# A change to a kernel

A Trainium2 kernel in raw Bass. Each change is traced through the code before it is run; then its result is given, and at the end why.

## The inputs

From the reference program:

~~~python
D_MODEL = 1024
BATCH = 1
SEQ = 512
DEPTH = 2
N_MIXERS = 2
N_HEADS = 16
HEAD_DIM = D_MODEL // N_HEADS
ATTN_WIDTH = N_HEADS * HEAD_DIM
Q_BLOCK = 128
CONV_WIDTH = D_MODEL
CONV_TAPS = 3
PLE_DIM = 256
N_ATTN_LAYERS = (DEPTH + 1) // 2
N_CONV_LAYERS = DEPTH // 2
ATTN_IN_COLS = 4 * ATTN_WIDTH + N_HEADS
CONV_IN_COLS = 4 * CONV_WIDTH
RMS_EPS = 1e-6
kernel_name = "fox_shortconv_interleaved_hybrid"
_drawn_inputs = setup_inputs
def setup_inputs(seed: int = 0) -> dict:
    key = jax.random.key(seed)
    ks = jax.random.split(key, 16)
    f32 = jnp.float32
    d = D_MODEL
    x = jax.random.normal(ks[0], (BATCH, SEQ, d), f32)
    p = jax.random.normal(ks[1], (DEPTH, BATCH, SEQ, PLE_DIM), f32)
    attn_w_in = jax.random.normal(ks[2], (N_ATTN_LAYERS, d, ATTN_IN_COLS), f32) * d ** -0.5
    attn_b_f = jax.random.uniform(ks[3], (N_ATTN_LAYERS, N_HEADS), f32, 1.0, 4.0)
    attn_w_out = jax.random.normal(ks[4], (N_ATTN_LAYERS, ATTN_WIDTH, d), f32) * ATTN_WIDTH ** -0.5
    conv_w_in = jax.random.normal(ks[5], (N_CONV_LAYERS, d, CONV_IN_COLS), f32) * d ** -0.5
    conv_kernel = jax.random.normal(ks[6], (N_CONV_LAYERS, CONV_TAPS, CONV_WIDTH), f32) * CONV_TAPS ** -0.5
    conv_w_out = jax.random.normal(ks[7], (N_CONV_LAYERS, CONV_WIDTH, d), f32) * CONV_WIDTH ** -0.5
    norm_pre = 1.0 + 0.05 * jax.random.normal(ks[8], (DEPTH, d), f32)
    norm_post = 1.0 + 0.05 * jax.random.normal(ks[9], (DEPTH, d), f32)
    pe_norm = 1.0 + 0.05 * jax.random.normal(ks[10], (DEPTH, d), f32)
    pe_w_gate = jax.random.normal(ks[11], (DEPTH, d, d), f32) * d ** -0.5
    pe_w_proj = jax.random.normal(ks[12], (DEPTH, PLE_DIM, d), f32) * PLE_DIM ** -0.5
    return {"x": x, "p": p,
            "attn_w_in": attn_w_in, "attn_b_f": attn_b_f, "attn_w_out": attn_w_out,
            "conv_w_in": conv_w_in, "conv_kernel": conv_kernel, "conv_w_out": conv_w_out,
            "norm_pre": norm_pre, "norm_post": norm_post,
            "pe_norm": pe_norm, "pe_w_gate": pe_w_gate, "pe_w_proj": pe_w_proj}
def setup_inputs(seed=0):
    import zlib
    import numpy as np
    out = dict(_drawn_inputs(seed))
    spreads = {}
    factors = {'pe_norm': 5.23}
    for name, (base, spread) in spreads.items():
        noise = np.random.default_rng([zlib.crc32(name.encode()), seed]).standard_normal(out[name].shape)
        drawn = base * np.exp(spread * noise) if base else spread * noise
        out[name] = __import__('jax').numpy.asarray(drawn.astype(out[name].dtype))
    for name, factor in factors.items():
        out[name] = (out[name] * factor).astype(out[name].dtype)
    return out
~~~

## The kernel

This version passes the check below. Parts that the changes do not touch are left out, as marked.

~~~python
from contextlib import ExitStack
import numpy as np
import concourse.bass as bass
from concourse import mybir
F32 = mybir.dt.float32
F32R = mybir.dt.float32r
ALU = mybir.AluOpType
ACT = mybir.ActivationFunctionType
P = 128
SEQ = 512
D = 1024
KT = D // P
TT = SEQ // P
HEADS = 16
DH = D // HEADS
PAIRS = HEADS // 2
PLE = 256
PLE_KT = PLE // P
TAPS = 3
EPS = 1e-6
MASKED = -1e30
RING = 4
RAW = 2
LOGIT_BUFS = 4
PT_STEP = (TT - 1) * P
PLE_STEPS = KT // 2
WIDE = 2
STEP_QKVZ = 0
TAIL_STEPS = 2 * (KT - 1) + PLE_STEPS
STEP_OUT = [STEP_QKVZ + 4 * PAIRS, STEP_QKVZ + 4 * PAIRS + TAIL_STEPS + 4 * KT]
STEP_PLE = [s + KT - 1 for s in STEP_OUT]
STEP_GATE = [s + PLE_STEPS for s in STEP_PLE]
STEP_CONV = STEP_OUT[0] + TAIL_STEPS
SLOT_QKVZ = 0
SLOT_OUT = [SLOT_QKVZ + 4 * PAIRS, SLOT_QKVZ + 4 * PAIRS + 6 * KT]
SLOT_GATE = [s + KT for s in SLOT_OUT]
SLOT_CONV = SLOT_GATE[0] + KT
SLOTS = SLOT_GATE[1] + KT
PLE_AFTER = [6, 8]
F_PART = 32
TR_BANKS = 3
SUM_IN_PSUM = 3
USE_V = 0
USE_T = -8
ACT_H = [0, 3 * KT]
ACT_U = [KT, 4 * KT]
ACT_G = [2 * KT, 5 * KT]
SCORE_AT = {0: 0, 1: 1, 2: 2, 3: 3, 6: 4, 7: 5, 8: 6, 9: 7}
TRANSPOSE_AT = {3: 0, 4: 1, 5: 2, 6: 3, 9: 4, 10: 5, 11: 6, 12: 7}
PV_AT = {8: 0, 13: 1}
SUM_AT = {9: 0, 14: 1}
WEIGHTS_AT = 2
V_AT = 14
GROUPS = 16
PLE_COPY_AT = {1: [0], 2: [1], 3: [3]}
PLE_COPY_BEHIND = {2: [2]}
P_AT = 4
NORM_AFTER = KT - 3
SQUARES_AT = {0: [0], 2: [1], 4: [2], 6: [3]}
SUMS_AT = {4: [1], 6: [2], 7: [3, 4, 5, 6, 7]}
SQUARE_BANKS = 4
TURN_0_WEIGHTS = {5: [0], 8: [1], 14: [2, 3]}
WARM = 11
LO_TILES = 2
def wait(eng, sem, count):
    if not isinstance(count, int) or count > 0:
        eng.wait_ge(sem, count)
def stream(slot):
    return slot + sum(slot > s + after for s in SLOT_OUT for after in PLE_AFTER)
def ple_stream(l, k):
    return stream(SLOT_OUT[l] + PLE_AFTER[k]) + 1
def tile_step(first, m):
    return first + m - (m > WIDE)
def trunk(nc, xT_in, pT_in, weights, f_in, b_f_in, pre_in, post_in, pe_in, taps_in, outT):
    negc_dram = nc.dram_tensor("negc_scratch", [HEADS, SEQ], F32).ap()
    ctx = ExitStack()
    with ctx:
        def sb(name, shape, dt=F32, at=ctx):
            return at.enter_context(nc.sbuf_tensor(name, shape, dt))
        def sem(name):
            return ctx.enter_context(nc.semaphore(name))
        xT = sb("xT", [P, KT, SEQ])
        act_hi = [sb(f"act{i}_hi", [P, KT, SEQ], F32R) for i in range(2)]
        act_lo = [sb(f"act{i}_lo", [P, KT, SEQ], F32R) for i in range(2)]
        w_raw = [sb(f"w_raw{i}", [P, KT, P]) for i in range(RAW)]
        w_hi = [sb(f"w_hi{i}", [P, KT, P], F32R) for i in range(RING)]
        w_lo = [sb(f"w_lo{i}", [P, KT, P], F32R) for i in range(RING)]
        ident = sb("ident", [P, P])
# ... lines 89 to 154 left out
        ps_pj = [ctx.enter_context(nc.psum_tensor(f"ps_pj{i}", [P, SEQ], F32)) for i in range(2)]
        ps_sc = [ctx.enter_context(nc.psum_tensor(f"ps_sc{i}", [P, SEQ], F32)) for i in range(2)]
        ps_tr = [ctx.enter_context(nc.psum_tensor(f"ps_tr{i}", [P, SEQ], F32)) for i in range(TR_BANKS)]
        ps_o = ctx.enter_context(nc.psum_tensor("ps_o", [P, SEQ], F32))
# ... lines 159 to 169 left out
        pj_done = sem("pj_done")
# ... lines 171 to 191 left out
        q_hi_done = sem("q_hi_done")
        q_lo_done = sem("q_lo_done")
        k_hi_done = sem("k_hi_done")
        qk_ready = sem("qk_ready")
        v_hi_done = sem("v_hi_done")
        z_tanh_done = sem("z_tanh_done")
# ... lines 198 to 219 left out
        g_scaled = sem("g_scaled")
        x_new = sem("x_new")
        v_self = sem("v_self")
        g_tanh = sem("g_tanh")
# ... lines 224 to 228 left out
        def count(c, per, m0, jj):
            return c + per * m0 + 2 * per * jj
        def halved(c, per, m0, jj):
            return (c + per * m0) // 2 + per * jj
        def tr_uses(c, m0, jj):
            return c // TR_BANKS + 9 // TR_BANKS * (m0 + 2 * jj)
        def last_step(slot):
            for l in range(2):
                for first_slot, first in ((SLOT_OUT[l], STEP_OUT[l]), (SLOT_GATE[l], STEP_GATE[l])):
                    m = slot - first_slot
                    if 0 <= m < KT:
                        return tile_step(first, m - (m == WIDE))
            return slot + (TAIL_STEPS - 2 * KT) * (slot >= SLOT_CONV)
        def parts(l, m):
            n = 2 if l == 1 and m == KT - 1 else 1
            return [slice(i * SEQ // n, (i + 1) * SEQ // n) for i in range(n)]
        def causal(pt, i):
            part = pt[:, i * P:i * P + PT_STEP * (i + 1)]
            return part.rearrange("p (k c) -> p k c", c=PT_STEP)[:, :, 0:P]
        @block.sync
        def _(sp):
            def load_slot(slot, place):
                wait(sp, w_ready, slot - RAW + 1)
                src = weights[bass.ds(slot, 1), :, :].rearrange("o p (k c) -> p (o k) c", c=P)
                sp.dma_start(w_raw[place % RAW][:], src).then_inc(w_loaded[place % RAW], 16)
            def load_bias(a, h):
                wait(sp, logit_ready, 8 * a - 8 + 4 * h + 4)
                for i in range(TT):
                    n = (i + 1) * P
                    row = negc_dram[bass.ds(2 * a + h, 1), 0:n]
                    sp.dma_start(bias[h][:, i, 0:n], row.to_broadcast([P, n])).then_inc(bias_loaded[h], 16)
            for k in range(KT):
                sp.dma_start(xT[:, k, :], xT_in[k]).then_inc(x_loaded[k], 16)
                if k == 0:
                    sp.dma_start(g_pre[:], pre_in).then_inc(g_loaded[0], 16)
                    sp.dma_start(f_raw[:], f_in).then_inc(f_loaded, 16)
                    load_slot(0, 0)
            load_slot(1, 1)
            sp.dma_start(b_f[:], b_f_in).then_inc(g_loaded[1], 16)
            load_slot(2, 2)
            load_slot(3, 3)
            sp.wait_ge(f_chain, 1)
            sp.dma_start(negc_dram, f_negc[:]).then_inc(negc_stored, 16)
            sp.wait_ge(negc_stored, 16)
            load_bias(0, 1)
            load_slot(4, 4)
            load_slot(5, 5)
            load_slot(6, 6)
            sp.dma_start(g_post[:], post_in).then_inc(g_loaded[2], 16)
            sp.dma_start(g_pe[:], pe_in).then_inc(g_loaded[3], 16)
            sp.dma_start(taps[:], taps_in).then_inc(g_loaded[4], 16)
            for slot in range(7, 10):
                load_slot(slot, slot)
            def turn(m):
                load_bias(m, 0)
                load_slot(6 + 4 * m, 6)
                load_slot(7 + 4 * m, 7)
                load_bias(m, 1)
                load_slot(8 + 4 * m, 8)
                load_slot(9 + 4 * m, 9)
            with sp.Fori(1, PAIRS) as m:
                turn(m)
            after = stream(SLOT_CONV) + RAW
            for slot in range(6 + 4 * PAIRS, after):
                load_slot(slot, slot)
                if slot == 7 + 4 * PAIRS:
                    sp.wait_ge(act_ready, ACT_U[0] + KT)
                    sp.dma_start(p_in[:], pT_in[0]).then_inc(p_loaded, 16)
            with sp.Fori(0, KT) as m:
                for j in range(4):
                    load_slot(4 * m + after + j, after + j)
            sp.wait_ge(p_ready, 1)
            sp.dma_start(p_in[:], pT_in[1]).then_inc(p_loaded, 16)
            for slot in range(after + 4 * KT, stream(SLOTS)):
                load_slot(slot, slot)
            for m in range(KT):
                for i, tokens in enumerate(parts(1, m)):
                    sp.wait_ge(x_new, 3 * KT + m + i + 1)
                    sp.dma_start(outT[m, :, tokens], xT[:, m, tokens]).then_inc(stored, 16)
            sp.wait_ge(stored, 16 * (KT + 1))
# ... lines 309 to 321 left out
            def weight_lo(slot, place):
                pool.wait_ge(w_hi_done, slot + stream(place) - place + 1)
                if place in [slot + 4 for slot in SLOT_GATE]:
                    pool.wait_ge(w_ready, stream(place))
                for k in range(0, KT, LO_TILES):
                    tiles = slice(k, k + LO_TILES)
                    last = nc.gpsimd.tensor_tensor(w_lo[place % RING][:, tiles], w_raw[stream(place) % RAW][:, tiles],
                                                   w_hi[place % RING][:, tiles], ALU.subtract)
                last.then_inc(w_ready, 1)
            def mask_rows(a, h):
                pool.wait_ge(bias_loaded[h], 64 * a + 64 * h)
                for i in range(TT):
                    diagonal = bias[h][:, i, i * P:(i + 1) * P]
                    nc.gpsimd.tensor_tensor(diagonal, diagonal, future, ALU.add).then_inc(bias_ready[h], 1)
            def turn(m):
                weight_lo(3 + 4 * m, 3)
                weight_lo(4 + 4 * m, 4)
                mask_rows(m, 0)
                weight_lo(5 + 4 * m, 5)
                weight_lo(6 + 4 * m, 6)
                mask_rows(m, 1)
# ... lines 343 to 355 left out
            def add_square(n):
                if n % KT > 0:
                    pool.wait_ge(sq_ready, n - n // KT)
                    pool.wait_ge(acc_done, n)
                    nc.gpsimd.tensor_tensor(acc[:], acc[:], sq[n % 2][:], ALU.add).then_inc(acc_done, 1)
# ... lines 361 to 372 left out
        def _(act):
            def weight_hi(slot, place):
                position = stream(place)
                act.wait_ge(w_loaded[position % RAW], 16 * (position // RAW + 1) + (16 // RAW) * (slot - place))
                if place >= RING:
                    act.wait_ge(pj_done, last_step(place - RING) + 1 + (slot - place))
                nc.scalar.copy(w_hi[place % RING][:], w_raw[position % RAW][:]).then_inc(w_hi_done, 1)
            def ple_weight_hi(l, k):
                position = ple_stream(l, k)
                act.wait_ge(w_loaded[position % RAW], 16 * (position // RAW + 1))
                nc.scalar.copy(w_ple_hi[:, k], w_raw[position % RAW][:].rearrange("p k c -> p (k c)")
                               ).then_inc(w_hi_done, 1)
            def log_exp_tables():
                nc.scalar.preload_act_table_set("natural_log_exp_and_others")
            def x_square(n):
                out = x_acc if n == 0 else ps_square[(n - 1) % SQUARE_BANKS]
                wait(act, x_sum, n - SQUARE_BANKS)
                nc.scalar.activation(out[:], xT[:, n, :], ACT.Square).then_inc(x_sq_act, 1)
            log_exp_tables()
            act.wait_ge(g_loaded[0], 16)
            for k in range(KT):
                act.wait_ge(x_loaded[k], 16)
                nc.scalar.activation(act_hi[0][:, k, :], xT[:, k, :], ACT.Copy, scale=g_pre[:, 0, k:k + 1]
                                     ).then_inc(act_hi_done, 1)
                if k == 0:
                    act.wait_ge(f_loaded, 16)
                    nc.scalar.copy(f_w[:, :, 0:F_PART], f_raw[:]).then_inc(f_hi_done, 1)
                for n in SQUARES_AT.get(k, []):
                    x_square(n)
            act.wait_ge(w_hi_done, 1)
            weight_hi(1, 1)
            for n in range(4, KT):
                x_square(n)
            def norm_scale(n, out, power=-0.5):
                act.wait_ge(ms_done, n + 1)
                nc.scalar.activation(ln_ms[:], ps_o[:], ACT.Ln, bias=EPS).then_inc(ln_done, 1)
                act.wait_ge(ln_done, n + 1)
                nc.scalar.activation(out, ln_ms[:], ACT.Exp, scale=power).then_inc(rs_ready, 1)
            def acc_round(n):
                act.wait_ge(acc_done, KT * n)
                nc.scalar.copy(acc_hi[:], acc[:]).then_inc(acc_hi_done, 1)
            def norm_keep():
                nc.scalar.activation(rs[:], ln_ms[:], ACT.Exp, scale=-0.5).then_inc(rs_kept, 1)
            act.wait_ge(f_done, 1)
            nc.scalar.copy(f_half[:], ps_sc[0][F_PART:F_PART + HEADS, :]).then_inc(f_half_done, 1)
            norm_scale(0, rs[:])
            weight_hi(2, 2)
            act.wait_ge(g_loaded[1], 16)
            act.wait_ge(f_scaled, 1)
            nc.scalar.activation(f_abs[:], f_x[1][:], ACT.Abs, bias=b_f[:]).then_inc(f_act, 1)
            act.wait_ge(f_act, 1)
            nc.scalar.activation(f_ln[:], f_abs[:], ACT.Exp, scale=-1.0).then_inc(f_act, 1)
            act.wait_ge(f_act, 2)
            nc.scalar.activation(f_ln[:], f_ln[:], ACT.Ln, bias=1.0).then_inc(f_act, 1)
            nc.scalar.preload_act_table(ACT.Tanh)
            def score_exp(u, m0, jj):
                act.wait_ge(logit_ready, count(u + 1 - 8, 8, m0, jj))
                b, n = u % LOGIT_BUFS, (u % TT + 1) * P
                nc.scalar.activation(logit[b][:, 0:n], logit[b][:, 0:n], ACT.Exp, scale=-1.0, bias=nmax[:, b:b + 1],
                                     accum_out=rsum[:, b:b + 1]).then_inc(exp_done, 1)
            def pt_round(u, m0, jj):
                n = USE_T + 9 * m0 + u
                act.wait_ge(tr_done, count(USE_T + u + 1, 9, m0, jj))
                if u % TT == 0:
                    wait(act, pv_done, count(u // TT - 2, 2, m0, jj))
                i = u % TT
                nc.scalar.copy(causal(pt_hi, i), ps_tr[n % TR_BANKS][:, 0:(i + 1) * P].rearrange("p (k c) -> p k c", c=P)
                               ).then_inc(pt_hi_done, 1)
            def head_half(h, m0, jj):
                act.wait_ge(pv_done, count(h - 1, 2, m0, jj))
                wait(act, o_free, count(h + 1 - 4, 2, m0, jj))
                own, other = slice(h * DH, h * DH + DH), slice(DH - h * DH, 2 * DH - h * DH)
                nc.scalar.copy(o_half[own, :], ps_o[other, :]).then_inc(o_half_done, 1)
            def turn(m0, jj, project, attend):
                m = m0 + 2 * jj
                b = m0 % 2
                s = STEP_QKVZ + 4 * m0
                for g in range(GROUPS):
                    if attend and g in TRANSPOSE_AT:
                        pt_round(TRANSPOSE_AT[g], m0, jj)
                    if attend and g in SCORE_AT:
                        score_exp(SCORE_AT[g], m0, jj)
                    if g == 1 and attend:
                        act.wait_ge(pj_free[(s - 1) % 2], halved(STEP_QKVZ - 1, 4, m0, jj) + 1)
                        nc.scalar.activation(z_tanh[:], scaled[1][:], ACT.Tanh, scale=0.5
                                             ).then_inc(z_tanh_done, 1)
                    if g in (4, 5) and project:
                        h = g - 4
                        act.wait_ge(pj_free[s % 2], halved(STEP_QKVZ, 4, m0, jj) + 1)
                        for r in range(2):
                            last = nc.scalar.copy(q_hi[b][h][r * DH:r * DH + DH, :], scaled[0][h * DH:h * DH + DH, :])
                        last.then_inc(q_hi_done, 1)
                    if g == 8 and project:
                        act.wait_ge(pj_free[(s + 1) % 2], halved(STEP_QKVZ + 1, 4, m0, jj) + 1)
                        for h in range(2):
                            own = slice(h * DH, h * DH + DH)
                            last = nc.scalar.copy(k_st[b][h][own, :], scaled[1][own, :])
                        last.then_inc(k_hi_done, 1)
                    if g == WEIGHTS_AT and not project:
                        weight_hi(SLOT_OUT[0] + 3, SLOT_OUT[0] + 3)
                    if g % 4 == WEIGHTS_AT and project and attend:
                        weight_hi(count(3 + g // 4, 4, m0, jj), 3 + 4 * m0 + g // 4)
                    if attend and g in SUM_AT:
                        head_half(SUM_AT[g], m0, jj)
                    if g == V_AT and project:
                        n = USE_V
                        act.wait_ge(tr_done, count(USE_V + 1, 9, m0, jj))
# ... lines 480 to 484 left out
                        last.then_inc(v_hi_done, 1)
                    if not attend:
                        for j in TURN_0_WEIGHTS.get(g, []):
                            weight_hi(3 + j, 3 + j)
                    if attend and g == GROUPS - 1:
                        act.wait_ge(u_ready, m)
                        nc.scalar.copy(act_hi[1][:, bass.ds(m - 1, 1), :], o_u[:].rearrange("p (o c) -> p o c", o=1)
# ... lines 492 to 500 left out
            def square(n, src):
                if n == 2 * KT:
                    act.wait_ge(g_scaled, WIDE + 1)
                    nc.scalar.activation(ps_wide[:], src, ACT.Square).then_inc(acc_done, 1)
                elif n % KT == 0:
                    act.wait_ge(ms_done, n // KT + 1)
                    nc.scalar.activation(acc[:], src, ACT.Square).then_inc(acc_done, 1)
                else:
                    wait(act, acc_done, n - 1)
                    nc.scalar.activation(sq[n % 2][:], src, ACT.Square).then_inc(sq_ready, 1)
            for l in range(2):
                a_g, a_h = act_hi[l], act_hi[1 - l]
                log_exp_tables()
                if l == 1:
                    weight_hi(SLOT_OUT[l] + 3, SLOT_OUT[l] + 3)
                for m in range(KT):
                    s = tile_step(STEP_OUT[l], m)
                    if m == WIDE:
                        act.wait_ge(wide_done, 2 * l + 1)
                        bank = ps_wide
# ... lines 521 to 524 left out
                    if m == 0:
                        act.wait_ge(g_loaded[2], 16)
                    last = nc.scalar.activation(yT[:, m, :], bank[:], ACT.Copy, scale=g_post[:, l, m:m + 1])
                    if m != WIDE:
                        last.then_inc(pj_free[s % 2], 1)
                    if m < KT - 1:
                        weight_hi(SLOT_OUT[l] + m + 4, SLOT_OUT[l] + m + 4)
                    if m + 4 in PLE_AFTER:
                        ple_weight_hi(l, PLE_AFTER.index(m + 4))
                    if m == P_AT:
                        act.wait_ge(p_loaded, 16 * l + 16)
                        nc.scalar.copy(p_hi[:], p_in[:]).then_inc(p_hi_done, 1)
                weight_hi(SLOT_GATE[l] + 3, SLOT_GATE[l] + 3)
                norm_scale(3 * l + 1, ps_o[:])
                act.wait_ge(g_loaded[3], 16)
                def ple_copy(m):
                    s = STEP_PLE[l] + m
                    act.wait_ge(pj_done, s + 1)
                    nc.scalar.copy(pleT[:, m, :], ps_pj[s % 2][:]).then_inc(pj_free[s % 2], 1)
                for m in range(KT):
                    act.wait_ge(x_new, 2 * KT * l + m + 1)
                    nc.scalar.activation(a_g[:, m, :], xT[:, m, :], ACT.Copy, scale=g_pe[:, l, m:m + 1]
                                         ).then_inc(act_hi_done, 1)
                    for tile in PLE_COPY_AT.get(m, []):
                        ple_copy(tile)
                    square(3 * KT * l + KT + m, xT[:, m, :])
                    for tile in PLE_COPY_BEHIND.get(m, []):
                        ple_copy(tile)
                acc_round(3 * l + 2)
                def gate_copy(m):
                    wait(act, g_scaled, (WIDE + 1) * l)
                    s = STEP_GATE[l] + m
                    act.wait_ge(pj_done, s + 1)
                    nc.scalar.copy(g_raw[m][:], ps_pj[s % 2][:]).then_inc(pj_free[s % 2], 1)
                def gate_weight(m):
                    if m < KT + 3 * (l == 0):
                        weight_hi(SLOT_GATE[l] + m, SLOT_GATE[l] + m)
                gate_copy(0)
                gate_copy(1)
# ... lines 564 to 566 left out
                def gate_next(m):
                    if l == 0 and m >= 0:
                        act.wait_ge(x_new, KT + m + 1)
                        nc.scalar.activation(a_h[:, m, :], xT[:, m, :], ACT.Copy, scale=g_pre[:, 1, m:m + 1]
                                             ).then_inc(act_hi_done, 1)
                        square(2 * KT + m, xT[:, m, :])
                for m in range(KT):
# ... lines 574 to 576 left out
                    for i, tokens in enumerate(parts(l, m)):
                        if m <= WIDE:
                            act.wait_ge(g_scaled, (WIDE + 1) * l + m + 1)
                        else:
                            s = tile_step(STEP_GATE[l], m) + i
                            act.wait_ge(pj_free[s % 2], s // 2 + 1)
                        nc.scalar.activation(t_b[m % 2][:, tokens], t_a[m % 2][:, tokens], ACT.Tanh, scale=0.5
                                             ).then_inc(g_tanh, 1)
                    gate_next(m - 1)
# ... lines 586 to 590 left out
                if l == 0:
# ... lines 592 to 595 left out
                    with act.Fori(0, KT) as m:
                        for j in range(4):
                            slot = SLOT_CONV + 3 + j
                            weight_hi(4 * m + slot, slot)
                        sz = STEP_CONV + 3
                        act.wait_ge(pj_free[sz % 2], sz // 2 + 1 + 2 * m)
                        nc.scalar.activation(cv_t[:], cv_z[:], ACT.Tanh, scale=0.5).then_inc(cz_tanh, 1)
                        act.wait_ge(cv_self, 6 * m + 6)
                        nc.scalar.copy(act_hi[0][:, bass.ds(m, 1), :], cv_z[:].rearrange("p (o c) -> p o c", o=1)
                                       ).then_inc(act_hi_done, 1)
        @block.vector
        def _(dve):
            for k in range(KT):
                dve.wait_ge(act_hi_done, k + 1)
                nc.vector.scalar_tensor_tensor(act_lo[0][:, k, :], xT[:, k, :], g_pre[:, 0, k:k + 1],
                                               act_hi[0][:, k, :], ALU.mult, ALU.subtract
                                               ).then_inc(act_ready, 1)
                if k == 0:
                    dve.wait_ge(w_loaded[0], 16)
                    nc.vector.tensor_copy(w_hi[0][:], w_raw[0][:]).then_inc(w_hi_done, 1)
                for n in SUMS_AT.get(k, []):
                    dve.wait_ge(x_sq_act, n + 1)
                    wait(dve, x_sum, n - 1)
                    nc.vector.tensor_tensor(x_acc[:], ps_square[(n - 1) % SQUARE_BANKS][:], x_acc[:], ALU.add
                                            ).then_inc(x_sum, 1)
            dve.wait_ge(f_half_done, 1)
            nc.vector.tensor_tensor(f_x[0][:], ps_sc[0][0:HEADS, :], f_half[:], ALU.add).then_inc(f_sum, 1)
            dve.wait_ge(rs_ready, 1)
            dve.wait_ge(f_sum, 1)
            nc.vector.tensor_tensor(f_x[1][:], f_x[0][:], rs[0:HEADS, :], ALU.mult).then_inc(f_scaled, 1)
            dve.wait_ge(g_loaded[1], 16)
            dve.wait_ge(f_scaled, 1)
            nc.vector.tensor_scalar(f_min[:], f_x[1][:], b_f[:], 0.0, ALU.add, ALU.min).then_inc(f_floor, 1)
            def forget_sums():
                dve.wait_ge(f_floor, 1)
                dve.wait_ge(f_act, 3)
                nc.vector.tensor_tensor_scan(f_negc[:], f_ln[:], f_min[:], 0.0, ALU.add, ALU.subtract
                                             ).then_inc(f_chain, 1)
            def first_bias():
                dve.wait_ge(consts, 5)
                dve.wait_ge(negc_wide, 1)
                for i in range(TT):
                    n = (i + 1) * P
                    nc.vector.scalar_tensor_tensor(bias[0][:, i, 0:n], ps_negc[:, 0:n], float(D), mask[:, SEQ - n:SEQ],
                                                   ALU.mult, ALU.add).then_inc(bias_ready[0], 1)
            def score_logits(u, m0, jj):
                h, i, b, n = u // TT, u % TT, u % LOGIT_BUFS, (u % TT + 1) * P
                dve.wait_ge(sc_done, count(u + 1 - 8, 8, m0, jj))
                if i == 0:
                    dve.wait_ge(bias_ready[h], count(0, 4, m0, jj))
                if u >= LOGIT_BUFS:
                    dve.wait_ge(tr_done, count(USE_T + u - 4 + 1, 9, m0, jj))
                else:
                    wait(dve, tr_done, count(USE_T - 9 + u + 4 + 1, 9, m0, jj))
                nc.vector.memset(gap[:, b:b + 1], 0.0)
                nc.vector.tensor_tensor_reduce(out=logit[b][:, 0:n], in0=ps_sc[u % 2][:, 0:n], in1=bias[h][:, i, 0:n],
                                               scale=-1.0, scalar=3e38, op0=ALU.add, op1=ALU.min,
                                               accum_out=nmax[:, b:b + 1]).then_inc(logit_ready, 1)
            def normalise(u, m0, jj):
                b, n = u % LOGIT_BUFS, (u % TT + 1) * P
                dve.wait_ge(exp_done, count(u + 1 - 8, 8, m0, jj))
                nc.vector.reciprocal(rrec[:, b:b + 1], rsum[:, b:b + 1]).then_inc(rec_done, 1)
                dve.wait_ge(rec_done, count(u + 1 - 8, 8, m0, jj))
                nc.vector.tensor_scalar(logit[b][:, 0:n], logit[b][:, 0:n], rrec[:, b:b + 1], None, ALU.mult
                                        ).then_inc(prob_ready, 1)
            def pt_rest(u, m0, jj):
                n, i = USE_T + 9 * m0 + u, u % TT
                dve.wait_ge(pt_hi_done, count(u + 1 - 8, 8, m0, jj))
                nc.vector.tensor_tensor(causal(pt_lo, i), ps_tr[n % TR_BANKS][:, 0:(i + 1) * P].rearrange("p (k c) -> p k c", c=P),
                                        causal(pt_hi, i), ALU.subtract).then_inc(tr_free[n % TR_BANKS], 1)
            def head_sum(h, m0, jj):
                dve.wait_ge(o_half_done, count(h - 1, 2, m0, jj))
                own = slice(h * DH, h * DH + DH)
                nc.vector.tensor_tensor(o_u[own, :], ps_o[own, :], o_half[own, :], ALU.add).then_inc(o_free, 1)
            def turn(m0, jj, project, attend):
                m = m0 + 2 * jj
                b = m0 % 2
                s = STEP_QKVZ + 4 * m0
                def scale(j):
                    bank = (s + j) % 2
                    dve.wait_ge(pj_done, count(STEP_QKVZ + j + 1, 4, m0, jj))
                    nc.vector.scalar_tensor_tensor(scaled[j % 2][:], ps_pj[bank][:], DH ** -0.5 if j == 0 else 1.0,
                                                   rs[:], ALU.mult, ALU.mult).then_inc(pj_free[bank], 1)
                for g in range(GROUPS):
                    if g == 0 and attend:
                        scale(-1)
                    if g == 4 and project:
                        scale(0)
                    if g == 4 and not attend:
                        scale(1)
                        forget_sums()
                    if g == 11 and not attend:
                        first_bias()
                    if g == 8 and project and attend:
                        scale(1)
                    if g == 12 and project:
                        dve.wait_ge(q_lo_done, m + 1)
                        scale(2)
                    if attend and g in SCORE_AT:
                        score_logits(SCORE_AT[g], m0, jj)
                    if attend and g - 1 in SCORE_AT:
                        normalise(SCORE_AT[g - 1], m0, jj)
                    if attend and g in TRANSPOSE_AT:
                        pt_rest(TRANSPOSE_AT[g], m0, jj)
                    if g == 2 and attend:
                        dve.wait_ge(z_tanh_done, m)
                        nc.vector.scalar_tensor_tensor(z_silu[:], z_tanh[:], 1.0, scaled[1][:], ALU.add, ALU.mult)
                    if g in (5, 6) and project:
                        h = g - 5
                        dve.wait_ge(q_hi_done, count(h + 1, 2, m0, jj))
                        for r in range(2):
                            part = slice(h * DH, h * DH + DH)
                            last = nc.vector.tensor_tensor(q_lo[b][h][r * DH:r * DH + DH, :], scaled[0][part, :],
                                                           q_hi[b][h][part, :], ALU.subtract)
                        if h == 1:
                            last.then_inc(q_lo_done, 1)
                    if g in (9, 10) and project:
                        h = g - 9
                        dve.wait_ge(k_hi_done, m + 1)
                        own, other = slice(h * DH, h * DH + DH), slice(DH - h * DH, 2 * DH - h * DH)
                        last = nc.vector.tensor_tensor(k_st[b][h][other, :], scaled[1][own, :],
                                                       k_st[b][h][own, :], ALU.subtract)
                        if h == 1:
                            last.then_inc(qk_ready, 1)
                    if attend and g - 1 in SUM_AT:
                        head_sum(SUM_AT[g - 1], m0, jj)
                    if attend and g == GROUPS - 1:
                        dve.wait_ge(o_free, count(0, 2, m0, jj))
                        nc.vector.scalar_tensor_tensor(o_u[:], o_u[:], 0.5, z_silu[:], ALU.mult, ALU.mult
                                                       ).then_inc(u_ready, 1)
                    if g == GROUPS - 1 and project:
                        n = USE_V
                        dve.wait_ge(v_hi_done, m + 1)
# ... lines 729 to 733 left out
                        last.then_inc(tr_free[n % TR_BANKS], 1)
                    if attend and g == GROUPS - 1:
                        dve.wait_ge(act_hi_done, m + KT)
                        tile = bass.ds(m - 1, 1)
# ... lines 738 to 746 left out
            def add_square(n):
                if n % KT > 0:
                    dve.wait_ge(sq_ready, n - n // KT)
                    dve.wait_ge(acc_done, n)
                    total = ps_wide if n // KT + 1 == SUM_IN_PSUM else acc
                    out = acc if n % KT == KT - 1 else total
                    nc.vector.tensor_tensor(out[:], total[:], sq[n % 2][:], ALU.add).then_inc(acc_done, 1)
            def chain(ins):
                ins.then_inc(v_self, 1)
                chained[0] += 1
                return chained[0]
            def acc_rest(n):
                dve.wait_ge(acc_hi_done, n)
                nc.vector.tensor_tensor(acc_lo[:], acc[:], acc_hi[:], ALU.subtract).then_inc(acc_lo_done, 1)
            for l in range(2):
                a_g, a_h = (act_hi[l], act_lo[l]), (act_hi[1 - l], act_lo[1 - l])
                def weight_lo(position, lo, hi):
                    dve.wait_ge(w_hi_done, position + 1)
                    dve.wait_ge(w_ready, position)
                    raw = w_raw[position % RAW][:].rearrange("p k c -> p (k c)")
                    nc.vector.tensor_tensor(lo, raw, hi, ALU.subtract).then_inc(w_ready, 1)
                def slot_lo(slot):
                    lo, hi = (w[slot % RING][:].rearrange("p k c -> p (k c)") for w in (w_lo, w_hi))
                    weight_lo(stream(slot), lo, hi)
# ... lines 771 to 785 left out
                for m in range(-1, KT + 1):
                    if 0 <= m < KT:
                        dve.wait_ge(v_self, links[m])
                        nc.vector.tensor_tensor(xT[:, m, :], xT[:, m, :], t_a[m % 2][:], ALU.add).then_inc(x_new, 1)
                    if m > 0:
                        dve.wait_ge(act_hi_done, ACT_G[l] + m)
# ... lines 792 to 799 left out
                def gate_rest(m):
                    if l == 0 and m >= 0:
                        dve.wait_ge(act_hi_done, ACT_H[1] + m + 1)
                        nc.vector.scalar_tensor_tensor(a_h[1][:, m, :], xT[:, m, :], g_pre[:, 1, m:m + 1],
                                                       a_h[0][:, m, :], ALU.mult, ALU.subtract
                                                       ).then_inc(act_ready, 1)
                        add_square(2 * KT + m)
                def gate_scale(m, i=0):
                    if m < WIDE:
                        s = STEP_GATE[l] + m
                        dve.wait_ge(pj_free[s % 2], s // 2 + 1)
                        nc.vector.tensor_tensor(t_a[m][:], g_raw[m][:], ps_o[:], ALU.mult).then_inc(g_scaled, 1)
                    elif m == WIDE:
                        dve.wait_ge(rs_kept, 2 * l + 1)
                        dve.wait_ge(wide_done, 2 * l + 2)
                        nc.vector.tensor_tensor(t_a[m % 2][:], ps_wide[:], rs[:], ALU.mult).then_inc(g_scaled, 1)
                    else:
                        s = tile_step(STEP_GATE[l], m) + i
                        tokens = parts(l, m)[i]
                        dve.wait_ge(pj_done, s + 1)
                        nc.vector.tensor_tensor(t_a[m % 2][:, tokens], ps_pj[s % 2][:, tokens], rs[:, tokens],
                                                ALU.mult).then_inc(pj_free[s % 2], 1)
                gate_scale(0)
                for m in range(KT):
                    whole = len(parts(l, m)) == 1
                    if m == 0:
                        gate_scale(1)
                    elif m > 1 and whole:
                        gate_scale(m)
                    gate_rest(m - 2)
                    ple = pleT[:, m, :] if m < PLE_STEPS else ps_ple[m - PLE_STEPS][:]
                    gated = t_a[m % 2] if m < PLE_STEPS else ps_ple[m - PLE_STEPS]
                    for i, tokens in enumerate(parts(l, m)):
                        if not whole:
                            gate_scale(m, i)
                        dve.wait_ge(g_tanh, KT * l + m + i + 1)
                        link = chain(nc.vector.scalar_tensor_tensor(gated[:, tokens], t_b[m % 2][:, tokens], 1.0,
                                                                    ple[:, tokens], ALU.add, ALU.mult))
                        dve.wait_ge(v_self, link)
                        nc.vector.scalar_tensor_tensor(xT[:, m, tokens], gated[:, tokens], 0.5, xT[:, m, tokens],
                                                       ALU.mult, ALU.add).then_inc(x_new, 1)
                gate_rest(KT - 2)
                gate_rest(KT - 1)
                if l == 1:
                    continue
                acc_rest(2)
                nc.vector.memset(cv_w[:, 0:TAPS - 1], 0.0).then_inc(cv_pad, 1)
                dve.wait_ge(rs_ready, 4)
                dve.wait_ge(cv_pad, 1)
                dve.wait_ge(g_loaded[4], 16)
                with dve.Fori(0, KT) as m:
                    s = [STEP_CONV + j for j in range(4)]
                    bank = [ps_pj[i % 2] for i in s]
                    dve.wait_ge(pj_done, 4 * m + s[0] + 1)
# ... lines 854 to 887 left out
        def _(pe):
            def products(bank, place, a, ks, first, last, w=None, tokens=slice(0, SEQ)):
                for k in ks:
                    w_h = w_hi[place % RING][:, k, :] if w is None else w[k][0]
                    w_l = w_lo[place % RING][:, k, :] if w is None else w[k][1]
                    out = bank[:, tokens]
                    nc.tensor.matmul(out, w_h, a[0][:, k, tokens], start=k == first, stop=False)
                    nc.tensor.matmul(out, w_h, a[1][:, k, tokens], start=False, stop=False)
                    end = nc.tensor.matmul(out, w_l, a[0][:, k, tokens], start=False, stop=k == last)
                return end
            act0, act1 = (act_hi[0], act_lo[0]), (act_hi[1], act_lo[1])
            def transposes(n, tiles):
                for t, tile in enumerate(tiles):
                    last = nc.tensor.transpose(ps_tr[n % TR_BANKS][:, t * P:(t + 1) * P], tile, ident[:])
                last.then_inc(tr_done, 1)
            def norm_mean(n):
                pe.wait_ge(acc_done, KT * n)
                nc.tensor.matmul(ps_o[:], mean_f[:], acc[:], start=True, stop=True).then_inc(ms_done, 1)
            def split_mean(n):
                pe.wait_ge(mean_rounded, 1)
                pe.wait_ge(acc_lo_done, n)
                nc.tensor.matmul(ps_o[:], mean_r[:], acc_hi[:], start=True, stop=False)
                nc.tensor.matmul(ps_o[:], mean_r[:], acc_lo[:], start=False, stop=True).then_inc(ms_done, 1)
            def first_hi(j, ks):
                pe.wait_ge(w_hi_done, SLOT_QKVZ + j + 1)
                for k in ks:
                    w = w_hi[(SLOT_QKVZ + j) % RING][:, k, :]
                    bank = ps_pj[(STEP_QKVZ + j) % 2]
                    nc.tensor.matmul(bank[:], w, act_hi[0][:, k, :], start=k == 0, stop=False)
                    nc.tensor.matmul(bank[:], w, act_lo[0][:, k, :], start=False, stop=False)
            def first_lo(j):
                pe.wait_ge(w_ready, SLOT_QKVZ + j + 1)
                for k in range(KT):
                    end = nc.tensor.matmul(ps_pj[(STEP_QKVZ + j) % 2][:], w_lo[(SLOT_QKVZ + j) % RING][:, k, :],
                                           act_hi[0][:, k, :], start=False, stop=k == KT - 1)
                end.then_inc(pj_done, 1)
            pe.wait_ge(consts, 3)
            for _ in range(WARM):
                nc.tensor.matmul(ps_pj[1][:, 0:P], mean_f[:], mean_f[:], start=True, stop=True)
            pe.wait_ge(f_ready, 1)
            for k in range(KT):
                pe.wait_ge(act_ready, k + 1)
                nc.tensor.matmul(ps_sc[0][0:2 * F_PART, :], f_w[:, k, :], act_hi[0][:, k, :], start=k == 0, stop=False)
                end = nc.tensor.matmul(ps_sc[0][0:2 * F_PART, :], f_w[:, k, :], act_lo[0][:, k, :], start=False,
                                       stop=k == KT - 1)
                if k == KT - 1:
                    end.then_inc(f_done, 1)
                first_hi(0, [k])
            first_hi(1, range(KT))
            pe.wait_ge(x_sum, KT - 1)
            nc.tensor.matmul(ps_o[:], mean_f[:], x_acc[:], start=True, stop=True).then_inc(ms_done, 1)
            first_lo(0)
            first_lo(1)
            pe.wait_ge(pj_free[0], 1)
            first_hi(2, range(KT))
            pe.wait_ge(f_chain, 1)
            nc.tensor.matmul(ps_negc[:], mean_f[0:1, :], f_negc[0:1, :], start=True, stop=True).then_inc(negc_wide, 1)
            first_lo(2)
            pe.wait_ge(pj_free[1], 1)
            first_hi(3, range(KT))
            pe.wait_ge(pj_free[0], 2)
            transposes(USE_V, [scaled[0][:, t * P:(t + 1) * P] for t in range(TT)])
            first_lo(3)
            def turn(m0, jj, project, attend):
                b = m0 % 2
                for g in range(GROUPS):
                    j = g // 4
                    s = STEP_QKVZ + 4 * m0 + j
                    if attend and g in TRANSPOSE_AT:
                        u = TRANSPOSE_AT[g]
                        pe.wait_ge(prob_ready, count(u + 1 - 8, 8, m0, jj))
                        wait(pe, tr_free[(USE_T + u) % TR_BANKS], tr_uses(USE_T + u, m0, jj))
                        transposes(USE_T + u, [logit[u % LOGIT_BUFS][:, k * P:(k + 1) * P] for k in range(u % TT + 1)])
                    if g == V_AT and project:
                        sv = STEP_QKVZ + 4 * m0 + 2
                        pe.wait_ge(pj_free[sv % 2], halved(STEP_QKVZ + 2, 4, m0, jj) + 1)
                        wait(pe, tr_free[USE_V % TR_BANKS], tr_uses(USE_V, m0, jj))
                        transposes(USE_V, [scaled[0][:, t * P:(t + 1) * P] for t in range(TT)])
                    if attend and g in SCORE_AT:
                        u = SCORE_AT[g]
                        h, i = u // TT, u % TT
                        if g == 0:
                            pe.wait_ge(qk_ready, count(0, 1, m0, jj))
                        if m0 == 1 and g == 0:
                            pe.wait_ge(f_sum, 1)
# ... lines 973 to 976 left out
                        nc.tensor.matmul(ps_sc[u % 2][:, keys], q_lo[1 - b][h][:, queries], k_st[1 - b][h][:, keys],
                                         start=False, stop=True).then_inc(sc_done, 1)
                    if project:
                        if g % 4 == 0:
                            pe.wait_ge(w_ready, count(SLOT_QKVZ + j + 1, 4, m0, jj))
# ... lines 982 to 984 left out
                        if g % 4 == 3:
                            end.then_inc(pj_done, 1)
                    elif not project and g < 2 * (KT - 1):
                        j, k = g // (KT - 1), g % (KT - 1)
                        s = STEP_OUT[0] + j
# ... lines 990 to 994 left out
                        products(ps_pj[s % 2], SLOT_OUT[0] + j, act1, [k], 0, KT - 1)
                    if attend and g in PV_AT:
                        h = PV_AT[g]
                        n = USE_T + 4 * h + 3
# ... lines 999 to 1012 left out
            def weights_ready(slot, more=0):
                pe.wait_ge(w_ready, stream(slot) + 1 + more)
            def step(s, slot, a, tiles, tokens_in_turn=(slice(0, SEQ),), between={}):
                weights_ready(slot)
                for i, tokens in enumerate(tokens_in_turn):
                    bank = (s + i) % 2
                    pe.wait_ge(pj_free[bank], (s + i) // 2)
                    for k in range(KT):
                        if k in between:
                            between[k]()
                        pe.wait_ge(act_ready, tiles + k + 1)
                        end = products(ps_pj[bank], slot, a, [k], 0, KT - 1, tokens=tokens)
                    end.then_inc(pj_done, 1)
            def side_by_side(s, slot, a, tiles, wide=False, between={}, from_k=0, lead=False):
                def part(k, j):
                    pe.wait_ge(act_ready, tiles + k + 1)
                    if j == 1 and k in between:
                        between[k]()
                    if k == 0:
                        weights_ready(slot + j)
                        pe.wait_ge(pj_free[(s + j) % 2], (s + j) // 2)
                    end = products(ps_pj[(s + j) % 2], slot + j, a, [k], 0, KT - 1)
                    if k == KT - 1:
                        end.then_inc(pj_done, 1)
                if lead:
                    part(from_k, 0)
                for k in range(from_k, KT):
                    if not lead:
                        part(k, 0)
                    elif k < KT - 1:
                        part(k + 1, 0)
                    part(k, 1)
                    if wide:
                        if k == 0:
                            weights_ready(slot + WIDE)
                        end = products(ps_wide, slot + WIDE, a, [k], 0, KT - 1)
                        if k == KT - 1:
                            end.then_inc(wide_done, 1)
            for l in range(2):
                a_u, a_g = (act1, act0) if l == 0 else (act0, act1)
                if l == 0:
                    weights_ready(SLOT_OUT[l] + WIDE)
                    products(ps_wide, SLOT_OUT[l] + WIDE, a_u, range(KT - 1), 0, KT - 1)
                side_by_side(STEP_OUT[l], SLOT_OUT[l], a_u, ACT_U[l], True, from_k=(KT - 1) * (1 - l), lead=l == 1)
                for m in range(WIDE + 1, KT):
                    step(tile_step(STEP_OUT[l], m), SLOT_OUT[l] + m, a_u, ACT_U[l])
                pe.wait_ge(p_ready, l + 1)
                pe.wait_ge(w_ready, ple_stream(l, PLE_KT - 1) + 1)
                def ple_tile(bank, m):
                    w = [(w_ple_hi[:, k, m * P:(m + 1) * P], w_ple_lo[:, k, m * P:(m + 1) * P])
                         for k in range(PLE_KT)]
                    for k in range(PLE_KT):
                        if m == NORM_AFTER and k == 1:
                            norm_mean(3 * l + 1)
                        end = products(bank, 0, (p_hi, p_lo), [k], 0, PLE_KT - 1, w)
                    return end
# ... lines 1069 to 1075 left out
                split_mean(2 * l + 1)
                for m in range(WIDE + 1, KT):
                    step(tile_step(STEP_GATE[l], m), SLOT_GATE[l] + m, a_g, ACT_G[l], parts(l, m))
                if l == 0:
                    side_by_side(STEP_CONV, SLOT_CONV, act1, ACT_H[1],
                                 between={KT - 3: lambda: split_mean(2)}, lead=True)
                    def conv_steps(m, js):
                        for j in js:
                            s, slot = STEP_CONV + j, SLOT_CONV + j
                            weights_ready(slot, 4 * m)
                            pe.wait_ge(pj_free[s % 2], 2 * m + s // 2)
                            end = products(ps_pj[s % 2], slot, act1, range(KT), 0, KT - 1)
                            end.then_inc(pj_done, 1)
# ... lines 1089 to 1091 left out
def slots(w):
    n = w.shape[1] // P
    return w.reshape(KT, P, n, P).transpose(2, 1, 0, 3).reshape(n, P, D)
def weight_stream(attn_w_in, attn_w_out, conv_w_in, conv_w_out, pe_w_gate, pe_w_proj):
    qkvz = slots(attn_w_in[0][:, :4 * D]).reshape(4, PAIRS, P, D).transpose(1, 0, 2, 3).reshape(4 * PAIRS, P, D)
    bchz = slots(conv_w_in[0]).reshape(4, KT, P, D)
    chbz = bchz[[1, 2, 0, 3]].transpose(1, 0, 2, 3).reshape(4 * KT, P, D)
    tails = []
    for i, w in enumerate((attn_w_out, conv_w_out)):
        tail = list(slots(w[0])) + list(slots(pe_w_gate[i]))
        for k in reversed(range(PLE_KT)):
            tail.insert(PLE_AFTER[k] + 1, pe_w_proj[i][k * P:(k + 1) * P])
        tails.append(np.stack(tail))
    return np.concatenate([qkvz, tails[0], chbz, tails[1]])
def kernel(**inputs):
# ... lines 1107 to 1125 left out
    args = [nc.dram_tensor(name, v.shape, mybir.dt.from_np(v.dtype), kind="ExternalInput").ap()
            for name, v in arrays.items()]
    out = nc.dram_tensor("out_0", (KT, P, SEQ), F32, kind="ExternalOutput").ap()
# ... lines 1129 to 1132 left out
~~~

## The check

Each version is built for the chip and then run in the instruction-level simulator with its race detector on. The run must end, and the outputs must be finite and agree with the reference within bounds. A version can fail by a data race, a semaphore race, a deadlock, NaN or inf, wrong values, a read of memory that it has not written, or a refusal by the build. The simulator fills memory that was never written with NaN and refuses most reads of bytes that still belong to an earlier tile. The race detector takes semaphore waits and drains, with what follows from them, as order. Queue order serves between TensorE's matmuls and transposes, except in the row-tile case below; on another engine it does not order a compute instruction's write after an earlier compute instruction's read, whatever the distance. It also counts as data races, when nothing orders them, two engines on one PSUM bank and 32-partition quadrant, reads included; two matmuls from different row tiles of one tiling mode into one bank and quadrant; and two Pool instructions in which different Q7 cores both read or both write the same 16 partitions, the cores being counted from each operand's start partition. A wait on an engine's compute instruction covers its earlier compute instructions. Most reads of SBUF or PSUM bytes last written under another tensor's name are refused, padding included.

## Change 1, to the kernel above

~~~diff
--- before.py
+++ after.py
@@ -56,10 +56,10 @@
 PLE_COPY_BEHIND = {2: [2]}
 P_AT = 4
 NORM_AFTER = KT - 3
-SQUARES_AT = {0: [0], 2: [1], 4: [2], 6: [3]}
+SQUARES_AT = {0: [0], 1: [1], 3: [2], 5: [3]}
 SUMS_AT = {4: [1], 6: [2], 7: [3, 4, 5, 6, 7]}
 SQUARE_BANKS = 4
-TURN_0_WEIGHTS = {5: [0], 8: [1], 14: [2, 3]}
+TURN_0_WEIGHTS = {8: [1], 14: [2, 3]}
 WARM = 11
 LO_TILES = 2
 def wait(eng, sem, count):
@@ -262,6 +262,7 @@
                 if k == 0:
                     sp.dma_start(g_pre[:], pre_in).then_inc(g_loaded[0], 16)
                     sp.dma_start(f_raw[:], f_in).then_inc(f_loaded, 16)
+                if k == 1:
                     load_slot(0, 0)
             load_slot(1, 1)
             sp.dma_start(b_f[:], b_f_in).then_inc(g_loaded[1], 16)
@@ -269,10 +270,10 @@
             load_slot(3, 3)
             sp.wait_ge(f_chain, 1)
             sp.dma_start(negc_dram, f_negc[:]).then_inc(negc_stored, 16)
+            load_slot(4, 4)
+            load_slot(5, 5)
             sp.wait_ge(negc_stored, 16)
             load_bias(0, 1)
-            load_slot(4, 4)
-            load_slot(5, 5)
             load_slot(6, 6)
             sp.dma_start(g_post[:], post_in).then_inc(g_loaded[2], 16)
             sp.dma_start(g_pe[:], pe_in).then_inc(g_loaded[3], 16)
@@ -424,6 +425,7 @@
             nc.scalar.activation(f_ln[:], f_abs[:], ACT.Exp, scale=-1.0).then_inc(f_act, 1)
             act.wait_ge(f_act, 2)
             nc.scalar.activation(f_ln[:], f_ln[:], ACT.Ln, bias=1.0).then_inc(f_act, 1)
+            weight_hi(3, 3)
             nc.scalar.preload_act_table(ACT.Tanh)
             def score_exp(u, m0, jj):
                 act.wait_ge(logit_ready, count(u + 1 - 8, 8, m0, jj))
@@ -633,6 +635,7 @@
                                              ).then_inc(f_chain, 1)
             def first_bias():
                 dve.wait_ge(consts, 5)
+                dve.wait_ge(qk_ready, 1)
                 dve.wait_ge(negc_wide, 1)
                 for i in range(TT):
                     n = (i + 1) * P
@@ -684,11 +687,14 @@
                     if g == 4 and not attend:
                         scale(1)
                         forget_sums()
+                    if g == 7 and not attend:
+                        dve.wait_ge(q_lo_done, 1)
+                        scale(2)
                     if g == 11 and not attend:
                         first_bias()
                     if g == 8 and project and attend:
                         scale(1)
-                    if g == 12 and project:
+                    if g == 12 and project and attend:
                         dve.wait_ge(q_lo_done, m + 1)
                         scale(2)
                     if attend and g in SCORE_AT:
@@ -824,7 +830,11 @@
                     whole = len(parts(l, m)) == 1
                     if m == 0:
                         gate_scale(1)
-                    elif m > 1 and whole:
+                    elif m == WIDE:
+                        gate_scale(m)
+                        dve.wait_ge(x_new, 2 * KT * l + KT + m)
+                        gate_scale(m + 1)
+                    elif m > WIDE + 1 and whole:
                         gate_scale(m)
                     gate_rest(m - 2)
                     ple = pleT[:, m, :] if m < PLE_STEPS else ps_ple[m - PLE_STEPS][:]
@@ -932,7 +942,7 @@
                                        stop=k == KT - 1)
                 if k == KT - 1:
                     end.then_inc(f_done, 1)
-                first_hi(0, [k])
+                first_hi(0, {0: [], 1: [0, 1]}.get(k, [k]))
             first_hi(1, range(KT))
             pe.wait_ge(x_sum, KT - 1)
             nc.tensor.matmul(ps_o[:], mean_f[:], x_acc[:], start=True, stop=True).then_inc(ms_done, 1)
~~~

### Trace

1. The diff, in order.
 - `SQUARES_AT`: squares 1, 2, 3 move to k = 1, 3, 5 (`ps_square`, `x_sq_act`).
 - `TURN_0_WEIGHTS`: `weight_hi(3, 3)` leaves g = 5.
 - SP: `load_slot(0, 0)` moves behind the load of xT tile 1.
 - SP: slots 4 and 5 load before the `negc_stored` wait and `load_bias(0, 1)`.
 - ACT: `weight_hi(3, 3)` follows the forget-gate Ln.
 - DVE `first_bias`: new wait `qk_ready` 1.
 - DVE turn 0: `scale(2)` moves from g = 12 to g = 7 (`scaled[0]`, `ps_pj[0]`, `pj_free[0]`).
 - DVE gate loop: `gate_scale(3)` moves into the trip m = 2, behind an `x_new` wait (`t_a[1]`).
 - PE: `first_hi(0, ...)` issues nothing at k = 0, then tiles 0 and 1 at k = 1.

2. Squares. `x_square(n)` reads `xT[:, n, :]`. ACT has waited on `x_loaded[0..k]` by trip k. Square 1 at k = 1, 2 at 3 and 3 at 5 all have n <= k. For n up to 4, `wait(act, x_sum, n - SQUARE_BANKS)` has a count of at most 0, and squares 1 to 4 go to four different banks. DVE takes them in the same order by `x_sq_act` n + 1. No read comes before its load.

3. Slot 0. DVE at k = 0 waits `w_loaded[0]` 16 before the copy to `w_hi[0]`. SP's two loads ahead of slot 0 need nothing from DVE. Does PE stall for good at k = 0? `first_hi(0, [])` still waits `w_hi_done` 1, which needs only that DMA and that copy. At k = 1 PE has waited `act_ready` 2 and issues tiles 0 and 1; `start=k == 0` uses the inner k, so tile 0 opens the group. k = 2 to 7 issue one tile each, so all eight tiles are covered once.

4. Weight 3 on ACT. Position 3 uses `w_raw[1]`; the wait is `w_loaded[1]` >= 32, so slots 1 and 3 have landed. `load_slot(3, 3)` waits `w_ready` 2 and stands before SP's `f_chain` wait. Could ACT then starve DVE's `f_chain`? `forget_sums` needs `f_act` 3, which the Ln ahead of the copy gives. `w_hi[3]` has no earlier reader. The `w_hi_done` order stays 0, 1, 2, 3, then 4 at g = 8 and 5, 6 at g = 14. The Copy precedes the preload of Tanh, and the Trainium skill's ScalarE page lists copy as filler in every table set.

5. Slots 4 and 5 early. `load_slot(4, 4)` waits `w_ready` 3 and `load_slot(5, 5)` waits `w_ready` 4. The latter is Pool's rest of slot 3, whose wait is `w_hi_done` 4, now met before turn 0. Is there a cycle through `load_bias(0, 1)`? Pool's printed `turn` does `weight_lo(3 + 4 * m, 3)` before any `mask_rows`; how turn 0 is called is left out. Slot 3's copy needs no bias. `w_ready` 4 also implies that both readers of slot 3 in `w_raw[1]` are done. Slot 6 waits `w_ready` 5 and stays behind the bias loads; `load_bias(0, 1)` has a `logit_ready` count of 0, so it starts at once after `negc_stored`.

6. `scale(2)` at g = 7. It waits `pj_done` 3, from `first_lo(2)`. PE reaches that after `pj_free[0]` 1 (`scale(0)`, g = 4), `f_chain` (`forget_sums`, g = 4) and `w_ready` 3. All are issued earlier on DVE or come from ACT and Pool, so there is no deadlock. Its write to `scaled[0]` follows ACT's reads (DVE waited `q_hi_done` 2 at g = 6) and DVE's own reads (`q_lo_done` 1). The g = 12 call now has `and attend`, so turn 0 does not scale twice. Bank 0 counts remain 1, then 2. PE's V transposes wait `pj_free[0]` 2.

7. What did the old place order? Formerly `pj_free[0]` 2 covered all DVE work through g = 11, and came back to DVE through the transposes and `v_hi_done`. One beneficiary was the g = 9 and 10 reads of `scaled[1]`, which `scale(-1)` of turn 1 overwrites on the same engine. Queue order does not serve there. The new `dve.wait_ge(qk_ready, 1)` does: the increment sits on the h = 1 subtraction at g = 10, before `first_bias` at g = 11, so it is met and covers both reads.

8. A second beneficiary was `first_bias` reading `ps_negc`. Does a PE write reach that bank too early? Its allocation is left out; the eight printed banks are already full, so it shares one. If it shares `ps_o`, the first new write is PV at g = 8 of turn 1, behind the transposes. If it shares `ps_tr[1]` or `ps_tr[2]`, the first transposes there wait `prob_ready`, hence logits issued after `first_bias`; the DVE semaphore covers those reads. If it shares `ps_tr[0]`, the V transposes could now run before `first_bias`. If it shares a score bank, the wait `qk_ready` 1 is too early, and lines 973 to 976 are left out. The printed lines do not establish a conflict, so this stays a risk.

9. `gate_scale(3)` at m = 2. It writes `t_a[1]`, last used by m = 1: ACT's Tanh read (DVE waited `g_tanh`), the gated write (`v_self`) and the xT update. The new wait is `x_new` >= 16l + 8 + 2, that is 10 or 26. Eight increments come from the first loop of layer l and two from gate tiles 0 and 1, so the m = 1 update is finished. At m = 3 the branch `m > WIDE + 1` is false, so there is no second scaling; m = 4 resumes, and at m = 7 of layer 1 the halves are scaled inside.

10. Does it block DVE? It waits `pj_done` for step STEP_GATE + 2, whose bank is freed by ACT's `gate_copy(0)`; weight GATE + 3 is rounded before `norm_scale`. The Tanh of tile 2 is not needed. ACT's square into `ps_wide` needs `g_scaled` 3, given by `gate_scale(2)` just before. The `pj_free` order per bank is unchanged. At m = 4 the write to `t_a[0]` follows the m = 3 `v_self` wait, which covers the m = 2 update's read.

11. Weighing. No printed line gives a certain fault. The two same-engine hazards opened by the moves, on `scaled[1]` and `t_a[1]`, are closed by `dve.wait_ge(qk_ready, 1)` and the new `x_new` wait. The riskiest access is the `ps_negc` read in `first_bias`, now later than `scale(2)`; a PSUM race there depends on the unseen bank. The forecast is a pass.

Verdict before the run: it passes the check (chance of passing: 73 in 100).

### Result

The version passed the check. It also gave the right result on a Trainium2 chip.

## Why change 1 passed

A near version failed with a data race:

~~~text
RaceCondition: Single-core race (core 0)
WRITE(t_a1) without proper synchronization with prior op READ(t_a1) which is DVE instruction #593, but this WRITE is only synchronized with DVE instructions through #592.
Prior Instruction I-2172 : DVE TensorScalarPtr wait:S[v_self]>=10 out=[dt.float32@xT_set+512:[[4096, 128], [1, 512]]] in=[dt.float32@t_a1_set:[[512, 128], [1, 512]], 0.5, dt.float32@xT_set+512:[[4096, 128], [1, 512]]] op0=AluOpType.mult reverse0=False op1=AluOpType.add reverse1=False apply_transpose=False is_tensor_scalar_addr=False is_scalar_tensor_tensor=True is_tensor_tensor_scan=False negate_second_output=False  update:S[x_new]++1
[cut]
~~~

From that version to this one:

~~~diff
--- before.py
+++ after.py
@@ -833,4 +833,5 @@
                     elif m == WIDE:
                         gate_scale(m)
+                        dve.wait_ge(x_new, 2 * KT * l + KT + m)
                         gate_scale(m + 1)
                     elif m > WIDE + 1 and whole:
~~~

The move that raced in the near version is `gate_scale(m + 1)` in the trip `m == WIDE`. For m = 2 it writes `t_a[1]`, which the m = 1 update of `xT` reads as `gated`. Both run on DVE, and by the check's stated rule queue order there does not order a write after an earlier read.

In the kernel before the change, `gate_scale(3)` came in trip 3. It stood after trip 2's `dve.wait_ge(v_self, link)`, which covers the earlier m = 1 update. Moved into trip 2, it stands ahead of that wait. The last wait left before it on DVE's own work is m = 1's `v_self` wait, which covers the `gated` write but not the update.

The near version lacks only `dve.wait_ge(x_new, 2 * KT * l + KT + m)`. Its message names WRITE(t_a1) against DVE instruction #593, with order only through #592. I-2172 is the m = 1 update: it waits `v_self` >= 10 (eight earlier links plus two), reads `t_a1_set`, touches xT at offset 512 and increments `x_new`. #592 is likely the `gated` write.

The added wait is 10 for layer 0 and 26 for layer 1, exactly the count after that update.

The trace in hindsight. The forecast was right. Step 9 decided it. Its wait values recount: layer 0 is 8 + 2 = 10, layer 1 is 16 + 8 + 2 = 26, and the last of these increments is on the m = 1 update. One count in step 3 is short: four loads stand ahead of slot 0 (xT tile 0, `g_pre`, `f_raw` and xT tile 1), not two; none of them waits on DVE, so its conclusion holds. 

Step 8 rested on left-out lines, the bank of `ps_negc`, and step 11 ranked that access as the riskiest. The near version's run shows the exposed place was `t_a[1]`, which step 11 names as closed. The simulator run finds no race on `ps_negc`, so that doubt is settled for the check. Step 5 also left open how Pool calls turn 0; the run ended, so no deadlock lay there.

To carry over. When a VectorE write into a rotating buffer is moved one trip earlier, find the wait that covered the buffer's last same-engine read and check that it still precedes the write. If it does not, recount the new wait against the increment on that reading instruction, in every layer.
